# A change to a kernel

A Trainium2 kernel in raw Bass. Each change is traced through the code before it is run; then its result is given, and at the end why.

## The inputs

From the reference program:

~~~python
D_MODEL = 1024
BATCH = 1
SEQ = 512
DEPTH = 1
MEM_LEN = 256
N_HEADS_MLA = 8
QK_NOPE_DIM = 64
QK_ROPE_DIM = 32
QK_HEAD_DIM = QK_NOPE_DIM + QK_ROPE_DIM
V_HEAD_DIM = 64
Q_LORA_RANK = 3 * D_MODEL // 8
KV_LORA_RANK = D_MODEL // 4
MLA_WIDTH = N_HEADS_MLA * V_HEAD_DIM
CONV_WIDTH = D_MODEL // 2
CONV_K = 3
N_HEADS_MEM = 4
MEM_HEAD_DIM = 128
MEM_WIDTH = N_HEADS_MEM * MEM_HEAD_DIM
N_BRANCH = 3
ROPE_BASE = 10000.0
Q_BLOCK = 128
EPS = 1e-6
IN_SIZES = (Q_LORA_RANK, KV_LORA_RANK, QK_ROPE_DIM,
            CONV_WIDTH, CONV_WIDTH, CONV_WIDTH,
            MEM_WIDTH,
            MLA_WIDTH, CONV_WIDTH, MEM_WIDTH,
            N_BRANCH * D_MODEL)
IN_WIDTH = sum(IN_SIZES)
HEAD_DIM = 64
N_FOX_HEADS = 8
N_DIL_HEADS = 8
FOX_WIDTH = N_FOX_HEADS * HEAD_DIM
DIL_WIDTH = N_DIL_HEADS * HEAD_DIM
MIX_WIDTH = FOX_WIDTH + DIL_WIDTH
IN_WIDTH_2 = 3 * FOX_WIDTH + N_FOX_HEADS + 3 * DIL_WIDTH
DILATION_PATTERNS = ((128, 1), (512, 4), (2048, 16))
RMS_EPS = 1e-6
def setup_inputs(seed=0):
    out = dict(first_inputs(seed))
    for name, value in second_inputs(seed + 1).items():
        if name != "x":
            out[name + "_2"] = value
    return out
def setup_inputs(seed=0):
    import zlib
    import numpy as np
    out = dict(_drawn_inputs(seed))
    spreads = {}
    factors = {'q_norm_g': 5.464,
     'kv_norm_g': 4.503,
     'q_head_g': 5.471,
     'k_head_g': 5.435,
     'mem_norm_g': 4.305,
     'mem_q_g': 5.167,
     'mem_k_g': 5.284,
     'conv_b': 3.089,
     'norm1_g_2': 4.041,
     'b_forget_2': 50.408,
     'norm2_g_2': 2.898}
    for name, (base, spread) in spreads.items():
        noise = np.random.default_rng([zlib.crc32(name.encode()), seed]).standard_normal(out[name].shape)
        drawn = base * np.exp(spread * noise) if base else spread * noise
        out[name] = __import__('jax').numpy.asarray(drawn.astype(out[name].dtype))
    for name, factor in factors.items():
        out[name] = (out[name] * factor).astype(out[name].dtype)
    return out
~~~

## The kernel

This version passes the check below. Parts that the changes do not touch are left out, as marked.

~~~python
from contextlib import ExitStack
import numpy as np
import concourse.bass as bass
from concourse import mybir
F32 = mybir.dt.float32
F32R = mybir.dt.float32r
BF16 = mybir.dt.bfloat16
U32 = mybir.dt.uint32
I32 = mybir.dt.int32
ALU = mybir.AluOpType
ACT = mybir.ActivationFunctionType
AX = mybir.AxisListType
P = 128
D = 1024
KD = D // P
T = 512
TB = T // P
MEM = 256
MB = MEM // P
HEADS = 8
QL, KVL = 3, 2
NOPE, ROPE = 64, 32
QKD = NOPE + ROPE
HALF = ROPE // 2
DH = 64
MEM_HEADS = 4
EPS = 1e-6
ATT2 = 16
TOPK = 16
# ... lines 30 to 40 stand in the diff
PEER_HEADS = 8
NKEYS = 128
NEG = -1e30
BIG = 3.0e38
COLS = {}
_n = 0
for _name, _k in (("norm", 8), ("qn", 3), ("kvn", 2), ("qh", 1), ("kh", 1), ("cw", 12), ("cb", 4), ("memn", 8),
                  ("mq", 1), ("mk", 1), ("bg", 24), ("norm1", 8), ("norm2", 8), ("bf", 1), ("invf", 1), ("eps", 1)):
    COLS[_name] = _n
    _n += _k
NCOLS = _n
CN = {}
_n = 0
for _name, _k in (("ident", 128), ("negid", 128), ("ones", 128), ("rot", 128), ("iota", 128), ("iota16", 16),
                  ("msf", 128), ("mtf", 128), ("msd", 512), ("mtd", 512), ("cnt", 512)):
    CN[_name] = _n
    _n += _k
NCONST = _n
NKEEP = CN["msf"]
LOADS = []
PROJ = []
STEPS = []
TEMPS = {}
POST_OF = []
def build_schedule():
    if STEPS:
        return
    def load(kind, i, n):
        LOADS.append((kind, i, n))
        return len(LOADS) - 1
    def proj(kind, i, loads, temp=False):
        n = len(PROJ)
        PROJ.append((kind, i, loads))
        if temp:
            TEMPS[n] = len(TEMPS)
            POST_OF.append(None)
        STEPS.append(("proj", n))
        return n
    posts = [0]
    def post(kind, i, ns):
        posts[0] += 1
        for n in ns:
            POST_OF[TEMPS[n]] = posts[0]
        STEPS.append(("post", kind, i, ns, posts[0]))
    def tile(kind, i, k, m, temp=False):
        return proj(kind, i, [load(kind, i, k * m)], temp)
    def pre_q(h):
        tile("uq", h, QL, QKD)
    def pre_k(h):
        tile("uk", h, KVL, NOPE)
    conv_ns = []
    def conv_part(c):
        conv_ns.append(tile("conv", c, KD, P, True))
        if c % 4 == 3:
            post("conv", c // 4, conv_ns[-4:])
# ... lines 96 to 108 left out
    L = load("uv", 0, KVL * 512)
# ... lines 110 to 209 left out
    for f in range(KD):
        post("res", f, [tile("wo", f, KD, P, True)])
        STEPS.append(("square", "x2", f))
        if f:
            STEPS.append(("sum", "x2", f - 1))
# ... lines 215 to 250 left out
    for f in range(KD):
        post("res2", f, [tile("wo2", f, KD, P, True)])
        STEPS.append(("square", "h2", f))
        if f:
            STEPS.append(("sum", "h2", f - 1))
# ... lines 256 to 264 left out
def norm_shape(key):
    if key in ("x", "x2", "h2"):
        return KD, D, T
    if key == "mem":
        return KD, D, MEM
# ... lines 270 to 278 left out
def program(nc, t_in, out):
    build_schedule()
    ctx = ExitStack()
    with ctx:
        def sem(name):
            return ctx.enter_context(nc.semaphore(name))
        LOW = 2 * KD * T + NKEEP + NCOLS + NCOLS % 2 + 640 + 24 + 3 * T + 2 + 2 * T
        HH = LOW + 16384
        SB = HH + 12288 + 24 * T
        def place(name, off, shape, dt):
            with nc.sbuf_tensor(name + "_before", [P, off], F32) if off else ExitStack():
                with nc.sbuf_tensor(name, [P] + shape, dt) as buffer:
                    return buffer
        low = place("low", 0, [LOW], F32)
        blocks = place("blocks", LOW, [SB - LOW], F32)
        TAIL = LOW + 16384 + 4096
        staged = place("staged", LOW, [16384], F32)
        tail = place("tail", TAIL, [SB - TAIL], F32)
# ... lines 297 to 319 left out
        row_no = expert_no[DENSE]
        row_gate = expert_gate[DENSE]
        hidden_no = region(o + 2 * P * TB, P).bitcast(U32)
        o += 3 * T + 2
        spare_off = o
        o += 2 * T
        assert o == LOW
        NW = 5
        ring = region(o, NW * 1024, NW)
        o += NW * 1024
        NE = 5
        ebuf = region(o, NE * T, NE)
        o += NE * T
        NQ = 3
        sq = region(o, NQ * T, NQ)
        o += NQ * T
        rs = region(o, T)
        o += T
        dtmp = region(o, T)
        o += T
        PT_off = o
        o += 4 * T
        mkT_off = o
        mkT = region(o, 4 * MEM, 4)
        o += 4 * MEM
        Pb = [region(o, T), region(spare_off, T), region(spare_off + T, T), region(lists_off + T, T)]
        o += T
        Q2 = region(o, 4 * T, 4)
        rtmp = region(o, T)
        cosT = region(o + T, T)
        sinT = region(o + 2 * T, T)
        qm1 = region(o + 3 * T, 2 * T, 2)
        mv_off = o + 3 * T
        o += 5 * T
        assert o <= HH
        o = HH + 12288
        oT = region(o, 12 * T, 12)
        oT_off = o
        memT = region(o + 8 * T, KD * MEM, KD)
        o += 12 * T
        R1 = o
        lat = region(o, 6 * T, 6)
        o += 6 * T
        km1_off = o
        km1 = region(o, 2 * T, 2)
        o += 2 * T
        mq = region(o, 4 * T, 4)
        K2 = region(o, 4 * T, 4)
        o += 4 * T
        zsm = lists
        memgate = lat[:, 0:4, :]
        cwork = zsm
        zc = region(lists_off + 2 * T, T + 2)
        assert o <= SB, o
        yT = region(R1, 4096, KD)
        def rt(off, n, k=None):
            return region(TAIL + off, n, k, (tail, TAIL))
        UR = rt(0, 4 * 1024, 4)
        AF = rt(8192, 4 * T, 4)
        pq = AF
        GR = rt(10240, 4 * TD, 4)
        sk = rt(12288, 2048, 16)
        cand = rt(14336, 1024)
        eq = rt(15360, 1024)
        sc = staged[:, 8192:8192 + 2 * PEER_HEADS * T].rearrange("p (i t) -> p i t", i=2 * PEER_HEADS)
        tva = rt(16384, 1024, 4).rearrange("p t (h k) -> p t h k", h=16)
        tia = rt(17408, 1024, 4).rearrange("p t (h k) -> p t h k", h=16).bitcast(U32)
        tif = rt(18432, 128)
        cs = rt(18560, 64, 4)
        ci = rt(18624, 64, 4).bitcast(U32)
        ca = rt(18688, 64).bitcast(U32)
        cbf = rt(18752, 128, 2)
        sel = rt(18880, 128, 2)
        ee = rt(19008, 512, 8)
        es = rt(19520, 16)
        assert TAIL + 19856 <= SB
        zeros = region(HH + 6144, 4 * TD)
        on_chip = staged[:, :].rearrange("p (e t) -> p e t", e=NL)
        VR = UR
        picked = rt(19856, P)
        rated = rt(19984, P)
        token = rt(20112, 4)
# ... lines 402 to 407 stand in the diff
        rows_in = region(4096, 4 * D, 4)
        VA = region(HH + 4096, TB * T).rearrange("p (t h d) -> p t h d", t=TB, h=HEADS)
        VB = region(R1, TB * T).rearrange("p (t h d) -> p t h d", t=TB, h=HEADS)
        mv = region(mv_off, MB * T, MB)
        PT = region(PT_off, 4 * T, 4)
        hh = place("h_high", HH, [KD, T], F32R)
        hl = place("h_low", 4096, [KD, T], F32R)
        B2 = [place("branch_weights0", lists_off, [2, 4 * P], F32R), place("branch_weights1", mkT_off, [2, 4 * P], F32R)]
        yl = place("y_low", R1, [KD, T], F32R)
        ol = place("o_low", oT_off, [12, T], F32R)
        oh = (place("o_high", HH + 4096, [8, T], F32R), place("o_high_mem", PT_off, [4, T], F32R))
        craw = region(oT_off, NCONST - NKEEP)
        pos_i = ebuf[:, 0, :].bitcast(I32)
        ident = const[:, CN["ident"]:CN["ident"] + P]
        ones = const[:, CN["ones"]:CN["ones"] + P]
        rot = const[:, CN["rot"]:CN["rot"] + P]
        iota = const[:, CN["iota"]:CN["iota"] + P]
        iota16 = const[:, CN["iota16"]:CN["iota16"] + 16]
        def col(name, i=0, p0=0, p1=P):
            return cols[p0:p1, COLS[name] + i:COLS[name] + i + 1]
        bank = [ctx.enter_context(nc.psum_tensor(f"bank{i}", [P, T], F32)) for i in range(8)]
        pj = [bank[0], bank[1]]
        ax = [bank[2], bank[7]]
        scb = [bank[3], bank[4], bank[5]]
        scb2 = [bank[3], bank[4], bank[5], bank[2], bank[7]]
        ob = bank[6]
        kept = nc.dram_tensor("kept_hidden", (NS, P, TD), F32, kind="Internal").ap()
        last_hidden = nc.dram_tensor("hidden_of_last_block", (NT, P, P), F32, kind="Internal").ap()
        gates = nc.dram_tensor("gates", (NKEYS, P, TD), F32, kind="Internal").ap()
        s_x = [sem(f"x_tiles_{c}_loaded") for c in range(4)]
        s_par = sem("params_loaded")
        s_const = sem("constants_loaded")
        s_raw = sem("masks_loaded")
        s_mem = sem("mem_loaded")
        s_pos = sem("positions_loaded")
        s_cast = sem("masks_cast")
        s_init = sem("buffers_set")
        s_zset = sem("zeros_set")
        s_init2 = sem("second_block_buffers_set")
        s_w = [sem(f"weights_in_slot{i}") for i in range(NW)]
        s_proj = sem("projections_done")
        s_evac = sem("projections_evacuated")
        s_post = sem("post_steps_done")
        s_sq = sem("squares_ready")
        s_squsd = sem("squares_used")
        s_aux = sem("aux_bank_written")
        s_auxfree = [sem("aux_bank0_read"), sem("aux_bank1_read")]
        s_whi = sem("weight_high_parts")
        s_wlo = sem("weight_low_parts")
        s_hk = sem("normalised_tiles_ready")
        s_chunk = sem("value_weight_chunks_done")
        s_rs = sem("reciprocal_roots_done")
        s_norm = sem("norm_steps_done")
        s_tab = sem("rope_tables_done")
        s_rope = sem("rope_steps_done")
        s_S = sem("score_rows_done")
        s_max = sem("row_maxima_done")
# ... lines 465 to 500 left out
        s_hid = sem("hidden_done")
# ... lines 502 to 505 left out
        s_uhi = sem("u_high_parts")
# ... lines 507 to 523 left out
        pi = {(k, i): n for n, (k, i, _) in enumerate(PROJ)}
# ... lines 525 to 551 left out
        for n, (_, _, loads) in enumerate(PROJ):
# ... lines 553 to 556 left out
        for n, (kind, _, loads) in enumerate(PROJ):
# ... lines 558 to 572 left out
        def flat(u, part):
            n = UNITS[u]
            if PROJ[n][0] == "br":
                return B2[slots[n]][:, part]
            return U2[:, slots[n], part].rearrange("p k e -> p (k e)")
        H_NO = {"x": 0, "x2": 1, "h2": 2}
        parts0 = {key: sum(n for _, n in PHASES[:i]) for i, (key, _) in enumerate(PHASES)}
        def unit_size(u):
            kind = PROJ[UNITS[u]][0]
# ... lines 582 to 586 left out
        def at_least(eng, sem, value):
            if not isinstance(value, int) or value > 0:
                eng.wait_ge(sem, value)
        def rounds(eng, n, body, first=False, last=False):
            a, b = int(first), n - int(last)
# ... lines 592 to 596 left out
            if last:
# ... lines 598 to 600 left out
        def _(sp):
# ... lines 602 to 606 left out
            def weights(L):
                kind, i, n = LOADS[L]
                if L >= NW:
# ... lines 610 to 612 left out
                    else:
                        sp.wait_ge(s_proj, last_use[L - NW] + 1)
# ... lines 615 to 619 left out
            for L in range(len(LOADS)):
# ... lines 621 to 627 left out
                if LOADS[L][:2] == ("wq", 3):
                    sp.wait_ge(s_proj, pi[("wo2", KD - 1)] + 1)
                    sp.dma_start(sk, t_in["sk"]).then_inc(s_sk, 16)
            def load_u(e, slot):
                at_least(sp, s_ulo, e - 3)
                sp.dma_start(UR[:, slot, :], t_in["uT"][bass.ds(e, 1)].rearrange("s p n -> p (s n)"))\
                    .then_inc(s_u[slot], 16)
            def keep(e, slot):
                sp.wait_ge(s_gelu, e + 1)
                sp.dma_start(kept[bass.ds(e, 1)].rearrange("s p n -> p (s n)"), AF[:, slot, 0:TD])\
                    .then_inc(s_kept[slot], 16)
                sp.dma_start(last_hidden[bass.ds(e, 1)].rearrange("s p n -> p (s n)"), AF[:, slot, TD:T])\
# ... lines 640 to 644 left out
            def load_values(m, e, slot):
                at_least(sp, s_vlo, m - 3)
                sp.dma_start(VR[:, slot, :], t_in["v"][bass.ds(e, 1)].rearrange("s p n -> p (s n)"))\
                    .then_inc(s_v[slot], 16)
            def load_gates(m, e, slot):
                at_least(sp, s_act, m - 3)
                sp.dma_start(GR[:, slot, :], gates[bass.ds(e, 1)].rearrange("s p n -> p (s n)"))\
                    .then_inc(s_g[slot], 16)
            def load_kept(m, e, slot):
                at_least(sp, s_alo, m - 3)
                sp.dma_start(AF[:, slot, 0:TD], kept[bass.ds(e, 1)].rearrange("s p n -> p (s n)"))\
                    .then_inc(s_h[slot], 16)
            sp.wait_ge(s_proj, pi[("wo2", KD - 1)] + 1)
# ... lines 658 to 660 left out
            for e in range(NS, NT):
                if e == NT - 4:
# ... lines 663 to 666 left out
                if e >= NT - 4:
                    sp.wait_ge(s_ulo, e + 1)
                    load_values(e + 4 - NT, NS + e + 4 - NT, e % 4)
                sp.wait_ge(s_gelu, e + 1)
                sp.dma_start(last_hidden[e], on_chip[:, e - NS, TD:T]).then_inc(s_rest, 16)
                if e + 4 < NT:
# ... lines 673 to 687 left out
            sp.dma_start(gf, t_in["gf"].to_broadcast([P, D])).then_inc(s_gf, 16)
# ... lines 689 to 694 left out
        def _(pool):
# ... lines 696 to 698 left out
            def low_weights(u):
                kind, _, loads = PROJ[UNITS[u]]
# ... lines 701 to 769 left out
            pool.wait_ge(s_hid, NT)
# ... lines 771 to 781 left out
        def _(pe):
            mm = nc.tensor.matmul
# ... lines 784 to 786 left out
            def proj(n):
                kind, i, loads = PROJ[n]
# ... lines 789 to 797 left out
                def run(nk, m, rhs, N=T):
                    for k in range(nk):
                        last = mm(ps[0:m, 0:N], w[:, k * m:(k + 1) * m], rhs(k),
                                  start=(k == 0), stop=(k == nk - 1))
                    return last
                def split(m, nk=KD):
# ... lines 804 to 807 left out
                    for k in range(nk):
# ... lines 809 to 812 left out
                        for j, (part, x) in enumerate(((0, high), (0, x_low[:, t, :]), (1, high))):
                            last = mm(ps[0:m, :], flat(u, part)[:, k * m:(k + 1) * m], x,
                                      start=(k == 0 and j == 0), stop=(k == nk - 1 and j == 2))
                    return last
# ... lines 817 to 822 left out
                def tok(lhs, nk, chunk):
                    for k in range(nk):
                        L = loads[k // chunk]
                        last = mm(ps[:, :], lhs(k), ring[:, L % NW, (k % chunk) * T:(k % chunk + 1) * T],
                                  start=(k == 0), stop=(k == nk - 1))
                        if kind == "v2" and i % TB == TB - 1 and k % chunk == chunk - 1 and k < nk - 1:
                            last.then_inc(s_chunk, 1)
                    return last
                if kind in SPLIT:
                    last = split(QKD if kind == "kpe" else P, 4 if kind == "br" else KD)
                elif kind == "uq":
                    pe.wait_ge(s_norm, norm_no["ql"])
                    last = run(QL, QKD, lambda k: lat[:, k, :])
                elif kind == "uk":
                    pe.wait_ge(s_norm, norm_no["kvl"])
                    last = run(KVL, NOPE, lambda k: lat[:, QL + k, :])
                elif kind == "uv":
                    pe.wait_ge(s_norm, norm_no["kvl"])
                    last = tok(lambda k: lat[:, QL + k, i * P:(i + 1) * P], KVL, KVL)
                elif kind == "mk":
                    pe.wait_ge(s_norm, norm_no["mem"])
                    last = run(KD, P, lambda k: memT[:, k, :], N=MEM)
                elif kind == "mv":
                    pe.wait_ge(s_norm, norm_no["mem"])
                    last = tok(lambda k: memT[:, k, i * P:(i + 1) * P], KD, 2)
                elif kind == "wf":
                    last = run(KD, 8, normalised)
                elif kind == "v2":
                    tb = i % TB
                    last = tok(lambda k: hT[:, k, tb * P:(tb + 1) * P], KD, 2)
                last.then_inc(s_proj, 1)
            def sum_squares(key, k):
# ... lines 855 to 860 left out
                mm(ax[i % 2][0:rows, 0:N], ones[0:rows, 0:rows], sq[0:rows, j % NQ, 0:N],
# ... lines 862 to 866 left out
            def rope(h, which):
# ... lines 868 to 871 left out
                mm(ax[i % 2][0:QKD, :], rot[0:QKD, 0:QKD], src[0:QKD, h % 2, :], start=True, stop=True)\
# ... lines 873 to 887 left out
            def S(a, qb):
# ... lines 889 to 901 left out
                N = (qb + 1) * P if a >= 12 else n_keys(a) * P
                last = mm(ps[:, 0:N], q[0:K, qb * P:(qb + 1) * P], k[0:K, 0:N], start=True, stop=(a < 12))
                if 12 <= a < 20:
                    last = mm(ps[:, qb * P:N], idb, msf, start=False, stop=True)
                elif a >= 20:
                    last = mm(ps[:, 0:N], idb, msd[:, T - N:T], start=False, stop=True)
                last.then_inc(s_S, 1)
            def X(a, kb):
# ... lines 910 to 912 left out
                for qb in range(q0(a, kb) // P, TB):
                    last = nc.tensor.transpose(ps[:, qb * P:(qb + 1) * P], Pb[qb][:, kb * P:(kb + 1) * P], ident)
                last.then_inc(s_X, 1)
            def PV(a, kb):
# ... lines 917 to 922 left out
                c0, nk, slot = q0(a, kb), n_keys(a), (x_no[(a, kb)] - 1) % 4
                if HEADS <= a < 12:
                    v = mv[:, kb, (a - HEADS) * P:(a - HEADS + 1) * P]
                else:
                    pair = (a if a < HEADS else (a - 12) % 8) // 2 * 2
                    v = (VA if a < 20 else VB)[:, kb, pair:pair + 2, :].rearrange("p h d -> p (h d)")
                mm(ob[:, c0:T], v, PT[:, slot, c0:T], start=(kb == 0), stop=(kb == nk - 1)).then_inc(s_PV, 1)
            def counts():
                pe.wait_ge(s_raw, 16)
                c = CN["cnt"] - NKEEP
                for m in range(4):
                    last = nc.tensor.transpose(ob[:, (3 - m) * P:(4 - m) * P], craw[:, c + m * P:c + (m + 1) * P],
                                               ident)
                last.then_inc(s_ct, 1)
            pe.wait_ge(s_const, 16)
            for s in STEPS:
                if s[0] == "proj":
                    proj(s[1])
                elif s[0] == "norm":
                    norm(s[1])
                elif s[0] == "sum":
                    sum_squares(s[1], s[2])
                elif s[0] == "rope":
                    rope(s[1], s[2])
                elif s[0] == "S":
                    S(s[1], s[2])
                elif s[0] == "cast":
                    counts()
                elif s[0] == "X":
                    X(s[1], s[2])
                elif s[0] == "PV":
                    PV(s[1], s[2])
                elif s[0] == "keys":
                    i = s[1]
                    if i == 0:
                        pe.wait_ge(s_sk, 16)
                    pe.wait_ge(s_evac, pi[("wq", i)] + 1)
                    if i >= 4:
                        pe.wait_ge(s_qe, i - 3)
                    for tb in range(TB):
                        last = mm(bank[3 + i % 4][:, tb * P:(tb + 1) * P], pq[:, i % 4, tb * P:(tb + 1) * P],
                                  sk[:, i, :], start=True, stop=True)
                    last.then_inc(s_qs, 1)
            pe.wait_ge(s_qe, 2 * PEER_HEADS)
            pe.wait_ge(s_evac, len(PROJ))
            for tb in range(TB):
                for dh in range(2):
                    for k in range(4):
                        last = nc.tensor.transpose(bank[2 * tb + dh][:, k * P:(k + 1) * P],
                                                   xT[:, 4 * dh + k, tb * P:(tb + 1) * P], ident)
            last.then_inc(s_hx, 1)
            pe.wait_ge(s_hxc, 2)
            def hidden(e, slot):
                pe.wait_ge(s_ulo, e + 1)
# ... lines 977 to 983 stand in the diff
                pe.wait_ge(s_vlo, j + 1)
                pe.wait_ge(s_alo, j + 1)
                for tb in range(DENSE):
                    for wa, wv in ((0, 0), (0, 1), (1, 0)):
                        for dh in range(2):
                            done = mm(bank[2 + 2 * tb + dh][:, :], A2[:, slot, wa, tb * P:(tb + 1) * P],
                                      V2[slot // 2][:, slot % 2, wv, dh * T:(dh + 1) * T],
                                      start=(first and wa == wv), stop=(last and wa == 1))
                done.then_inc(s_eo, 1)
            rounds(pe, NT // 4, lambda it, _: [hidden(it * 4 + u, u) for u in range(4)], first=True)
            for q in range(4):
                outputs(q, q, first=q == 0)
            with pe.Fori(1, ROUNDS - 1) as it:
                for q in range(4):
                    outputs(it * 4 + q, q)
            for q in range(4):
                outputs(NT - 4 + q, q, last=q == 3)
        @block.scalar
        def _(act):
            chain = [0]
            table = [None]
            def A(out, in_, function, **parameters):
                if function in (ACT.Ln, ACT.Exp):
                    if table[0] != "ln_exp":
                        nc.scalar.preload_act_table_set("natural_log_exp_and_others")
                        table[0] = "ln_exp"
                elif function not in (ACT.Square, ACT.Identity, ACT.Copy):
                    table[0] = function
                return nc.scalar.activation(out, in_, function, **parameters)
            def link(ins):
                chain[0] += 1
                ins.then_inc(s_rc, 1)
                act.wait_ge(s_rc, chain[0])
            def cast():
              act.wait_ge(s_raw, 16)
              act.wait_ge(s_const, 16)
              for dst, name, n in ((msf, "msf", 128), (msd, "msd", 512)):
                c = CN[name] - NKEEP
                nc.scalar.copy(dst, craw[:, c:c + n]).then_inc(s_cast, 1)
              act.wait_ge(s_ct, 1)
              nc.scalar.copy(cnt, ob[:, :]).then_inc(s_cast, 1)
              nc.scalar.copy(idb, ident).then_inc(s_cast, 1)
            def evac(n):
                kind, i, _ = PROJ[n]
                act.wait_ge(s_proj, n + 1)
                ps = pj[n % 2]
                if n in TEMPS:
                    j = TEMPS[n]
                    dst = ebuf[:, j % NE, :]
                    if j >= NE:
                        act.wait_ge(s_post, POST_OF[j - NE])
                    if kind == "conv" and i == 0:
                        act.wait_ge(s_tab, 1)
                    if kind == "r" and i == 0:
# ... lines 1038 to 1044 left out
                    else:
                        nc.scalar.copy(dst, ps[:, :]).then_inc(s_evac, 1)
                elif kind == "lat":
                    nc.scalar.copy(lat[:, i, :], ps[:, :]).then_inc(s_evac, 1)
                elif kind == "kpe":
                    nc.scalar.copy(lat[NOPE:QKD, 5, :], ps[NOPE:QKD, :]).then_inc(s_evac, 1)
                elif kind == "uq":
                    nc.scalar.copy(qm1[0:QKD, i % 2, :], ps[0:QKD, :]).then_inc(s_evac, 1)
                elif kind == "uk":
                    if i == 0:
                        act.wait_ge(s_evac, pi[("kpe", 0)] + 1)
                    nc.scalar.copy(km1[NOPE:QKD, i % 2, :], lat[NOPE:QKD, 5, :])
                    nc.scalar.copy(km1[0:NOPE, i % 2, :], ps[0:NOPE, :]).then_inc(s_evac, 1)
                elif kind in ("uv", "v2"):
                    V = VB if i >= TB else VA
                    src = ps[:, :].rearrange("p (h d) -> p h d", h=HEADS)
                    nc.scalar.copy(V[:, i % TB], src).then_inc(s_evac, 1)
                elif kind == "gate":
                    A(memgate[:, i - 4, :], ps[:, :], ACT.Silu).then_inc(s_evac, 1)
                elif kind == "qm":
                    nc.scalar.copy(mq[:, i, :], ps[:, :]).then_inc(s_evac, 1)
                elif kind == "mk":
                    nc.scalar.copy(mkT[:, i, :], ps[:, 0:MEM]).then_inc(s_evac, 1)
                elif kind == "mv":
                    nc.scalar.copy(mv[:, i, :], ps[:, :]).then_inc(s_evac, 1)
# ... lines 1070 to 1078 left out
                else:
# ... lines 1080 to 1082 left out
                    nc.scalar.copy(pq[:, i % 4, :], ps[:, :]).then_inc(s_evac, 1)
            def high_weights(u):
                kind, _, loads = PROJ[UNITS[u]]
                n = unit_size(u)
                L = loads[0]
                act.wait_ge(s_w[L % NW], 16 * (L // NW + 1))
                if came_before[UNITS[u]] is not None:
                    act.wait_ge(s_proj, came_before[UNITS[u]] + 1)
                nc.scalar.copy(flat(u, 0)[:, 0:n], ring[:, L % NW, 0:n]).then_inc(s_whi, 1)
            def square_summed(j):
# ... lines 1093 to 1095 left out
                else:
                    act.wait_ge(s_squsd, j + 1 - sum(1 for k in sq0 if sq0[k] + norm_shape(k)[0] - 1 <= j))
# ... lines 1098 to 1165 left out
            def high_probs(a, kb):
# ... lines 1167 to 1171 left out
                nc.scalar.copy(PT[:, (x - 1) % 4, c0:T], tile_bank[("X", a, kb)][:, c0:T]).then_inc(s_Ph, 1)
# ... lines 1173 to 1177 left out
                act.wait_ge(s_sm, h + 1)
                A(ee[:, h, :], ee[:, h, :], ACT.Exp).then_inc(s_ex, 1)
            for s in STEPS:
                if s[0] == "proj":
                    evac(s[1])
                    for u in split_after.get(s[1], []):
                        high_weights(u)
                elif s[0] == "sq":
                    squares(s[1])
                elif s[0] == "square":
                    squares(s[1], [s[2]])
                elif s[0] == "norm":
                    norm(s[1])
                elif s[0] == "rope_tables":
                    rope_tables()
                elif s[0] == "cast":
                    cast()
                elif s[0] == "S":
                    E(s[1], s[2])
                elif s[0] == "X":
                    high_probs(s[1], s[2])
                elif s[0] == "post" and s[1] == "forget":
                    forget(s[3][0])
                elif s[0] == "split":
                    for k in range(s[2], s[3]):
                        if s[1] == "b":
                            act.wait_ge(s_post, post_no[(("gate", "conv", "mgate")[k // 4], k % 4)])
                            if k == 0:
                                act.wait_ge(s_zero, 16 * NKEYS // 4)
                            nc.scalar.copy(oh[k // 8][:, k % 8, :], oT[:, k, :]).then_inc(s_hh, 1)
                            continue
                        if s[1] == "y":
                            act.wait_ge(s_post, post_no[("rb", 3 * k + 2)])
                            act.wait_ge(s_proj, pi[("r", 3 * KD - 1)] + 1)
                        else:
                            act.wait_ge(s_O, O_no[12 + 2 * k + 1])
                            act.wait_ge(s_proj, pi[("qk2", ATT2 - 1)] + 1)
                        nc.scalar.copy(hh[:, k, :], (yT if s[1] == "y" else oT)[:, k, :]).then_inc(s_hh, 1)
                elif s[0] == "high_h":
                    if s[1] == "x":
                        high_weights(0)
                    for k in range(KD):
                        if k < KD - 1:
                            act.wait_ge(s_hk, (KD - 1) * H_NO[s[1]] + k + 1)
                        else:
                            act.wait_ge(s_norm, norm_no[s[1]])
                        nc.scalar.copy(hh[:, k, :], hT[:, k, :]).then_inc(s_hh, 1)
                    if s[1] == "x":
                        high_weights(1)
                elif s[0] == "keys":
                    i = s[1]
                    if i in EXP_KEYS:
                        rank_exponentials(EXP_KEYS.index(i))
                    act.wait_ge(s_qs, i + 1)
# ... lines 1232 to 1251 stand in the diff
            with_exps = max(EXP_AT.values()) // 4 * 4 + 4
            for e in range(with_exps):
                for h in EXP_AT:
                    if EXP_AT[h] == e:
                        rank_exponentials(h)
                kept_tile(e, e % 4)
            with act.Fori(with_exps // 4, NS // 4) as it:
                for u in range(4):
                    kept_tile(it * 4 + u, u)
            def high_v(j, it, slot):
                act.wait_ge(s_v[slot], it * 16 + 16)
                at_least(act, s_eo, j - 3)
                nc.scalar.copy(V2[slot // 2][:, slot % 2, 0], VR[:, slot, :]).then_inc(s_vhi, 1)
            def high_a(j, slot):
                act.wait_ge(s_act, j + 1)
                nc.scalar.copy(A2[:, slot, 0], AF[:, slot, 0:TD]).then_inc(s_ahi, 1)
            act.wait_ge(s_tk, PEER_HEADS)
            for e in range(NS, NT):
                on_chip_tile(e)
                if e >= NT - 3:
                    high_v(e + 3 - NT, 0, e + 3 - NT)
                    high_a(e + 3 - NT, e + 3 - NT)
            high_v(3, 0, 3)
            high_a(3, 3)
            with act.Fori(1, ROUNDS) as it:
                for q in range(4):
                    high_v(it * 4 + q, it, q)
                    high_a(it * 4 + q, q)
            act.wait_ge(s_gf, 16)
            for i, tb in enumerate((DENSE, 0, 1, 2)):
                if tb == DENSE:
                    act.wait_ge(s_axpy, P)
                else:
                    act.wait_ge(s_ea, 2 * tb + 2)
                if i:
                    act.wait_ge(s_fsq, i)
                A(fsq, xT[:, 2 * tb:2 * tb + 2, :].rearrange("p k n -> p (k n)"), ACT.Square,
                  scale=D ** -0.5, accum_out=fss[:, tb:tb + 1]).then_inc(s_fsq, 1)
            act.wait_ge(s_fsq, TB)
            A(fss[:, 4:4 + TB], fss[:, 0:TB], ACT.Ln, bias=col("eps")).then_inc(s_fsq, 1)
            act.wait_ge(s_fsq, TB + 1)
            A(fss[:, 8:8 + TB], fss[:, 4:4 + TB], ACT.Exp, scale=-0.5).then_inc(s_fsq, 1)
        @block.vector
        def _(dve):
            V = nc.vector
            chain = [0]
            def link(ins):
                chain[0] += 1
                ins.then_inc(s_d, 1)
                dve.wait_ge(s_d, chain[0])
            ended = {}
            def end(ins, s, name):
                ended[name] = (s, ended.pop(name, (s, 0))[1] + 1)
                ins.then_inc(s, 1)
# ... lines 1306 to 1393 left out
            def S(a, qb):
                dve.wait_ge(s_S, s_no[(a, qb)])
                N = (qb + 1) * P if a >= 12 else n_keys(a) * P
                c = 4 * (a % 2) + qb
                V.tensor_reduce(nmx[:, c:c + 1], tile_bank[("S", a, qb)][:, 0:N], AX.X, ALU.max, negate=True).then_inc(s_max, 1)
            def normalise(a, qb):
                dve.wait_ge(s_E, s_no[(a, qb)])
                N = (qb + 1) * P if a >= 12 else n_keys(a) * P
# ... lines 1402 to 1432 left out
                    end(V.tensor_tensor(oT[:, 4 + i, :], w[:, 0, :], g, ALU.mult), s_post, "s_post")
                elif kind == "gate":
                    dve.wait_ge(s_O, HEADS)
                    end(V.tensor_tensor(oT[:, i, :], oT[:, i, :], e[0], ALU.mult), s_post, "s_post")
                elif kind == "mgate":
                    dve.wait_ge(s_O, HEADS + MEM_HEADS)
                    dve.wait_ge(s_evac, pi[("gate", 7)] + 1)
                    end(V.tensor_tensor(oT[:, 8 + i, :], oT[:, 8 + i, :], memgate[:, i, :], ALU.mult), s_post, "s_post")
                elif kind == "rb":
                    f, b = i // 3, i % 3
                    if b == 0:
                        end(V.tensor_tensor(yT[:, f, :], e[0], e[1], ALU.mult), s_post, "s_post")
                    else:
                        link(V.tensor_tensor(dtmp, e[0], e[1], ALU.mult))
                        end(V.tensor_tensor(yT[:, f, :], yT[:, f, :], dtmp, ALU.add), s_post, "s_post")
                    dve.wait_ge(s_post, post_no[("rb", i)])
                elif kind in ("res", "res2"):
                    end(V.tensor_tensor(xT[:, i, :], xT[:, i, :], e[0], ALU.add), s_post, "s_post")
                else:
                    assert kind == "forget"
                    z = e[0][0:8, :]
                    z0, z1, z2 = zsm[0:8, 0, :], zsm[0:8, 1, :], zsm[0:8, 2, :]
                    link(V.tensor_scalar(z0, z, 0.0, None, ALU.max))
                    V.scalar_tensor_tensor(z1, z, 0.0, z0, ALU.min, ALU.subtract).then_inc(s_fmag, 1)
                    dve.wait_ge(s_fch, 1)
                    link(V.scalar_tensor_tensor(z0, z, 0.0, z1, ALU.min, ALU.subtract))
                    link(V.tensor_scalar(z0, z0, -1.0, None, ALU.mult))
                    link(V.memset(z1, 1.0))
                    end(V.tensor_tensor_scan(z2, z1, z0, 0.0, ALU.mult, ALU.add), s_post, "s_post")
            for s in STEPS:
                if s[0] in ("norm", "rope", "O", "post"):
                    settle()
                if s[0] == "norm":
                    norm(s[1])
                elif s[0] == "split":
                    for k in range(s[2], s[3]):
                        low_part(s[1], k)
                elif s[0] == "low_h":
                    for k in range(KD):
                        if k < KD - 2:
                            dve.wait_ge(s_chunk, 3 + k // 2 + 1)
                        else:
                            dve.wait_ge(s_proj, pi[("v2", 2 * TB - 1)] + 1)
                        low_h("x2", k)
                elif s[0] == "rope_tables":
                    rope_tables()
                elif s[0] == "rope":
                    rope(s[1], s[2])
                elif s[0] == "S":
                    S(s[1], s[2])
                elif s[0] == "W":
                    normalise(s[1], s[2])
                elif s[0] == "O":
                    O(s[1])
                elif s[0] == "post":
# ... lines 1488 to 1495 stand in the diff
                b = sc[:, i, :].rearrange("p (t k) -> p t k", t=TB)
                for tb in range(TB):
                    ins = V.max(tva[:, tb, i, 0:8], b[:, tb, :])
                link(ins)
                for tb in range(TB):
                    ins = V.max_index(tia[:, tb, i, 0:8], tva[:, tb, i, 0:8], b[:, tb, :])
                link(ins)
                for tb in range(TB):
                    ins = V.match_replace(b[:, tb, :], tva[:, tb, i, 0:8], b[:, tb, :], -BIG)
                link(ins)
                yield
                for tb in range(TB):
                    ins = V.max(tva[:, tb, i, 8:16], b[:, tb, :])
                link(ins)
                for tb in range(TB):
                    ins = V.max_index(tia[:, tb, i, 8:16], tva[:, tb, i, 8:16], b[:, tb, :])
                link(ins)
            def retrieve(h):
                for w in range(2):
                    yield from sorted_half(2 * h + w)
                    yield
                c4 = cand.rearrange("p (t a b) -> p t a b", t=TB, a=16)
                ch = cand.rearrange("p (t n) -> p t n", t=TB)
                shape = [P, TB, 16, 16]
                link(V.tensor_tensor(c4, tva[:, :, 2 * h, :].unsqueeze(3).to_broadcast(shape),
                                     tva[:, :, 2 * h + 1, :].unsqueeze(2).to_broadcast(shape), ALU.add))
                numbers = tif.rearrange("p (t w m) -> p t w m", t=TB, w=2)
                link(V.tensor_copy(numbers, tia[:, :, 2 * h:2 * h + 2, :]))
                for tb in range(TB):
                    ins = V.max(cs[:, tb, 0:8], ch[:, tb, :])
                link(ins)
                yield
                for tb in range(TB):
                    ins = V.max_index(ci[:, tb, 0:8], cs[:, tb, 0:8], ch[:, tb, :])
                link(ins)
                for tb in range(TB):
                    ins = V.match_replace(ch[:, tb, :], cs[:, tb, 0:8], ch[:, tb, :], -BIG)
                link(ins)
                yield
                for tb in range(TB):
                    ins = V.max(cs[:, tb, 8:16], ch[:, tb, :])
                link(ins)
                V.tensor_tensor(ee[:, h, :].rearrange("p (t k) -> p t k", t=TB), cs,
                                cs[:, :, 0:1].to_broadcast([P, TB, 16]), ALU.subtract).then_inc(s_sm, 1)
                for tb in range(TB):
                    ins = V.max_index(ci[:, tb, 8:16], cs[:, tb, 8:16], ch[:, tb, :])
                link(ins)
                yield
                cif = ci.rearrange("p t k -> p (t k)")
                for w in range(2):
                    if w == 0:
                        link(V.tensor_scalar(ca, cif, 4, None, ALU.logical_shift_right))
                    else:
                        link(V.tensor_scalar(ca, cif, 15, None, ALU.bitwise_and))
# ... lines 1550 to 1558 left out
                number, place = cbf[:, 0, :], cbf[:, 1, :]
                ks = slice(TOPK * h, TOPK * (h + 1))
                link(V.scalar_tensor_tensor(number, sel[:, 0, :], float(NKEYS), sel[:, 1, :], ALU.mult, ALU.add))
                for tb in range(TB):
                    part = slice(TOPK * tb, TOPK * (tb + 1))
                    ins = V.tensor_scalar(place[:, part], number[:, part], float(TD if tb < DENSE else P),
                                          token[:, tb % DENSE:tb % DENSE + 1], ALU.mult, ALU.add)
                link(ins)
                link(V.tensor_copy(expert_lists[:, 0:DENSE, ks].bitcast(U32),
                                   place[:, 0:TOPK * DENSE].rearrange("p (t k) -> p t k", t=DENSE)))
                link(V.tensor_copy(row_no[:, ks], number[:, TOPK * DENSE:]))
                link(V.tensor_copy(hidden_no[:, ks], place[:, TOPK * DENSE:]))
# ... lines 1571 to 1584 left out
            for h in range(PEER_HEADS):
                for i, _ in enumerate(retrieve(h)):
                    for _ in range(0 if h < EARLY else FIRST_LOWS_AT[i] if h == EARLY else LOWS_AT[i]):
# ... lines 1588 to 1598 left out
            with dve.Fori(lows // 4, NT // 4) as it:
                for u in range(4):
                    low_u(it * 4 + u, u)
            def gated(j, it, slot, hid):
                dve.wait_ge(s_g[slot], it * 16 + 16)
                V.tensor_tensor(AF[:, slot, 0:TD], hid, GR[:, slot, :], ALU.mult).then_inc(s_act, 1)
                dve.wait_ge(s_vhi, j + 1)
                V.tensor_tensor(V2[slot // 2][:, slot % 2, 1], VR[:, slot, :], V2[slot // 2][:, slot % 2, 0].bitcast(F32),
                                ALU.subtract).then_inc(s_vlo, 1)
                dve.wait_ge(s_ahi, j + 1)
                V.tensor_tensor(A2[:, slot, 1], AF[:, slot, 0:TD], A2[:, slot, 0].bitcast(F32), ALU.subtract)\
# ... lines 1610 to 1616 left out
            def add_row(k, g, slot):
                dve.wait_ge(s_row[slot], g * 16 + 16)
                at_least(dve, s_axpy, k)
# ... lines 1620 to 1624 left out
            for q in range(4):
                dve.wait_ge(s_gelu, NS + q + 1)
                gated(q, 0, q, on_chip[:, q, 0:TD])
            def from_chip(it, first):
                rate(it - 1)
                for q in range(4):
                    gated(it * 4 + q, it, q, on_chip[:, bass.ds(it * 4 + q, 1), 0:TD].rearrange("p s t -> p (s t)"))
                    add_row(it * 4 + (q - 4), it - 1, q)
            def from_memory(it, _):
                rate(it - 1)
                for q in range(4):
                    dve.wait_ge(s_h[q], it * 16 + (16 - 4 * NL))
                    gated(it * 4 + q, it, q, AF[:, q, 0:TD])
# ... lines 1638 to 1644 left out
            for q in range(4):
                add_row(NT - 4 + q, ROUNDS - 1, q)
            dve.wait_ge(s_eo, NT)
            for u in range(2 * DENSE):
                V.tensor_tensor(xT[:, u, :], xT[:, u, :], bank[2 + u][:, :], ALU.add).then_inc(s_ea, 1)
# ... lines 1650 to 1654 left out
def _tiles(np_, w, cols_per_tile):
    K, F = w.shape
    t = w.reshape(K // 128, 128, F // cols_per_tile, cols_per_tile).transpose(2, 1, 0, 3)
    return np_.ascontiguousarray(t).reshape(F // cols_per_tile, 128, -1)
def _rows(np_, w, per):
    K, F = w.shape
# ... lines 1661 to 1688 left out
def kernel(**inputs):
# ... lines 1690 to 1720 left out
    arrays = {
# ... lines 1722 to 1733 left out
        "sk": a["peer_subkeys_2"][0].reshape(16, 128, 128).transpose(2, 0, 1),
# ... lines 1735 to 1748 left out
~~~

## The check

Each version is built for the chip and then run in the instruction-level simulator with its race detector on. The run must end, and the outputs must be finite and agree with the reference within bounds. A version can fail by a data race, a semaphore race, a deadlock, NaN or inf, wrong values, a read of memory that it has not written, or a refusal by the build. The simulator fills memory that was never written with NaN and refuses most reads of bytes that still belong to an earlier tile.

## Change 1, to the kernel above

~~~diff
--- before.py
+++ after.py
@@ -30,11 +30,11 @@
 NT = 128
 DENSE = 3
 TD = DENSE * P
-LOWS_AT = (2, 2, 1, 1, 2, 2, 1, 1)
-FIRST_LOWS_AT = (0, 0, 0, 2, 2, 1, 1, 2)
+LOWS_AT = (1, 2, 1, 2, 1, 2, 1, 2)
+FIRST_LOWS_AT = (0, 0, 0, 1, 2, 2, 1, 2)
 EARLY = 2
 EXP_KEYS = (6, 11)
-EXP_AT = {EARLY: 5, **{h: sum(FIRST_LOWS_AT) + sum(LOWS_AT) * (h - EARLY - 1) + 10 for h in range(EARLY + 1, 8)}}
+EXP_AT = {EARLY: 5, **{h: sum(FIRST_LOWS_AT) + sum(LOWS_AT) * (h - EARLY - 1) + 9 for h in range(EARLY + 1, 8)}}
 NS = 96
 NL = NT - NS
 ROUNDS = NT // 4
@@ -402,6 +402,7 @@
         gf = staged[:, 0:D]
         fsq = staged[:, D:2 * D]
         fss = staged[:, 2 * D:2 * D + 16]
+        U4 = place("u_tiles_split", HH + 4096, [4, 2, KD, P], F32R)
         U2 = place("u_split", TAIL + 4096, [2, 2, KD, P], F32R)
         V2 = [place("v_split0", TAIL + 12288, [2, 2, D], F32R), place("v_split1", HH, [2, 2, D], F32R)]
         A2 = place("a_split", TAIL + 16384, [4, 2, TD], F32R)
@@ -977,7 +978,7 @@
                 at_least(pe, s_gelu, e - 1)
                 for k in range(KD):
                     for w, x in ((0, hh), (0, hl), (1, hh)):
-                        last = mm(bank[slot % 2][:, :], U2[:, slot % 2, w, k, :], x[:, k, :],
+                        last = mm(bank[slot % 2][:, :], U4[:, slot, w, k, :], x[:, k, :],
                                   start=(k == 0 and x is hh and w == 0), stop=(k == KD - 1 and w == 1))
                 last.then_inc(s_hid, 1)
             def outputs(j, slot, first=False, last=False):
@@ -1232,20 +1233,22 @@
                     nc.scalar.copy(sc[:, i, :], bank[3 + i % 4][:, :]).then_inc(s_qe, 1)
             def high_u(e, slot):
                 act.wait_ge(s_u[slot], (e - slot) * 4 + 16)
-                at_least(act, s_hid, e - 1)
-                nc.scalar.copy(U2[:, slot % 2, 0].rearrange("p k e -> p (k e)"), UR[:, slot, :]).then_inc(s_uhi, 1)
+                at_least(act, s_hid, e - 3)
+                nc.scalar.copy(U4[:, slot, 0].rearrange("p k e -> p (k e)"), UR[:, slot, :]).then_inc(s_uhi, 1)
             def kept_tile(e, slot):
                 act.wait_ge(s_hid, e + 1)
                 at_least(act, s_kept[slot], (e - slot) * 8)
                 A(AF[:, slot, :], bank[slot % 2][:, :], ACT.Gelu).then_inc(s_gelu, 1)
-                high_u(e + 2, (slot + 2) % 4)
+                high_u(e + 3, (slot + 3) % 4)
             def on_chip_tile(e):
                 act.wait_ge(s_hid, e + 1)
                 A(on_chip[:, e - NS, :], bank[e % 2][:, :], ACT.Gelu).then_inc(s_gelu, 1)
-                if e + 2 < NT:
-                    high_u(e + 2, (e + 2) % 4)
+                if e + 3 < NT:
+                    high_u(e + 3, (e + 3) % 4)
             high_u(0, 0)
             high_u(1, 1)
+            act.wait_ge(s_proj, len(PROJ))
+            high_u(2, 2)
             act.wait_ge(s_hx, 1)
             for b in range(8):
                 nc.scalar.copy(xT[:, b, :], bank[b][:, :]).then_inc(s_hxc, 1)
@@ -1488,8 +1491,8 @@
                     post(s[1], s[2], s[3])
             def low_u(e, slot):
                 dve.wait_ge(s_uhi, e + 1)
-                V.tensor_tensor(U2[:, slot % 2, 1].rearrange("p k e -> p (k e)"), UR[:, slot, :],
-                                U2[:, slot % 2, 0].rearrange("p k e -> p (k e)").bitcast(F32),
+                V.tensor_tensor(U4[:, slot, 1].rearrange("p k e -> p (k e)"), UR[:, slot, :],
+                                U4[:, slot, 0].rearrange("p k e -> p (k e)").bitcast(F32),
                                 ALU.subtract).then_inc(s_ulo, 1)
             def sorted_half(i):
                 dve.wait_ge(s_qe, i + 1)
~~~

### Trace

**Step 1. The diff, hunk by hunk.**
1. `LOWS_AT`, `FIRST_LOWS_AT` and the `EXP_AT` constant change; they set where `low_u` and `rank_exponentials` fall.
2. `U4` is placed at float offset `HH + 4096`, shape `[4, 2, KD, P]`, F32R. `U2` stays.
3. `hidden` on PE reads `U4[:, slot, w, k, :]` in place of `U2[:, slot % 2, ...]`.
4. `high_u` waits `s_hid` at e - 3 instead of e - 1 and writes `U4[:, slot, 0]`. `kept_tile` and `on_chip_tile` run it three tiles ahead. A wait on `s_proj` and `high_u(2, 2)` are added.
5. `low_u` on DVE writes `U4[:, slot, 1]` and reads `U4[:, slot, 0]` and `UR[:, slot, :]`.

**Step 2. Counts in hunk 1.** `FIRST_LOWS_AT` sums to 0+0+0+1+2+2+1+2 = 8 and `LOWS_AT` to 12. Before, they were 0+0+0+2+2+1+1+2 = 8 and 12, so the total 8 + 5*12 = 68 is unchanged and divisible by 4. `s_sm` for a head is raised after yields 0 to 5 of `retrieve`. For h = 2 the lows issued by then are 0+0+0+1+2+2 = 5, and `EXP_AT[2]` = 5. `kept_tile(4)`, just before it, needs `s_hid` >= 5, hence `s_ulo` >= 5: met. For h = 3 the lows are 8 + (1+2+1+2+1+2) = 17, and `EXP_AT[3]` = 8 + 9 = 17. `kept_tile(16)` needs `s_ulo` >= 17: met exactly. For h = 7 both give 8 + 48 + 9 = 65.
In the other direction, DVE's 17th low needs `s_uhi` >= 17. With a lead of three, ACT has by tile 17 issued `high_u` up to 19, so `s_uhi` reaches 20. No cycle appears; the constants match the new lead.

**Step 3. Semaphore depth in hunk 4.** `high_u(e)` reuses a four-deep slot last read by `hidden(e - 4)`, which raises `s_hid` to e - 3. The wait `at_least(act, s_hid, e - 3)` is the right number for four slots. At e = 4 it wants 1, and `kept_tile(1)`, which issues it, has already waited for 2. The load count for e = 4, slot 0 is 4*4 + 16 = 32, the second load of that slot. In the loop, e + 3 with slot (u + 3) % 4 keeps e - slot a multiple of 4. The last call is `on_chip_tile(124)`, giving `high_u(127, 3)`. The counts hold.

**Step 4. Can the new `s_proj` wait hang?** `act.wait_ge(s_proj, len(PROJ))` comes after ACT has walked `STEPS`. `evac(n)` already waited for `s_proj` n + 1 for each n, the last one included. It adds no dependency.

**Step 5. Where does `U4` lie?** `place` takes its offset in F32 elements. `U4` holds 4 * 2 * 8 * 128 = 8192 elements, so it covers HH+4096 to HH+12288. `HH = LOW + 16384` and `TAIL = LOW + 16384 + 4096`, so TAIL = HH + 4096. `U4` therefore covers TAIL+0 to TAIL+8192.
The neighbours: `UR = rt(0, 4 * 1024, 4)` is TAIL+0 to TAIL+4096. `U2` is TAIL+4096 to TAIL+8192 and is no longer used by this loop. `AF = rt(8192, ...)` begins just past the end. The upper edge fits, while the lower half lies on `UR`.

**Step 6. Is `UR` moved anywhere?** The diff does not touch `UR`. `load_u` still writes `UR[:, slot, :]`, and both `high_u` and `low_u` still read it. Slot by slot, from TAIL:
- `U4[0, 0]`: 0 to 1024, the same bytes as `UR` slot 0.
- `U4[0, 1]`: 1024 to 2048, `UR` slot 1.
- `U4[1, 0]`: 2048 to 3072, `UR` slot 2.
- `U4[1, 1]`: 3072 to 4096, `UR` slot 3.
- `U4[2]` and `U4[3]`: 4096 to 8192, on the old `U2`, clear of `UR`.

**Step 7. First trips.** `load_u(e, slot)` waits only `at_least(sp, s_ulo, e - 3)`, which is nothing for e = 0 to 3. The calls that start the loop are in lines left out, but any load of tile 1, 2 or 3 goes through this function.
`high_u(0, 0)` waits `s_u[0]` >= 16, then copies `UR` slot 0 onto its own bytes as F32R.
`high_u(1, 1)` waits `s_u[1]` >= 16 and `s_uhi` is its only signal. It writes `U4[1, 0]`, which is `UR` slot 2. The DMA for tile 2 writes those bytes and signals `s_u[2]`. ACT waits on `s_u[2]` only in `high_u(2, 2)`, which comes later. Could the load instead be held behind the copy? Its guard for e = 2 is no wait on `s_ulo`, and `s_uhi` is awaited by DVE. Nothing printed orders the two writes. The Trainium skill's DMA page says only the full completion count of a DMA shows that its data has landed, and here the writer does not hold that count.

**Step 8. Other pairs.** `low_u(0, 0)` waits `s_uhi` >= 1 and writes `U4[0, 1]`, which is `UR` slot 1. `high_u(1, 1)` on ACT reads `UR` slot 1 with no wait on `s_ulo`, and DVE has not waited on `s_u[1]`. The engines are independent processors, as the skill's overview says, so this is a second unordered pair.
At the end, `load_values` into `VR = UR` follows `s_ulo` >= e + 1 and meets `hidden(e)`, released by the same `s_ulo` >= e + 1.

**Step 9. Would values survive if the timing were kind?** No. In slot 0, `low_u` reads `UR[:, 0]` and `U4[:, 0, 0]`, the same bytes, so the low part becomes 0, and it is written over tile 1's weights. This is a further fault behind the races.

**Step 10. Remaining places.** PSUM use keeps `bank[slot % 2]`, with `hidden` still waiting `s_gelu` at e - 1. The matmul's operands stay F32R in SBUF, one row per partition step. `hh` ends at HH+4096, where `U4` begins, and `V2[1]` ends there too. `sc` ends at HH. None of these adds a fault.

**Step 11. Weighing.** Slot counts, lead and head placement are consistent, and no deadlock shows. `place` deliberately overlays allocations, so the printed lines give no space refusal. The overlap of `U4` slots 0 and 1 with the live `UR` is present on every schedule. Its first meetings are the tile 2 DMA against `high_u(1, 1)` and `low_u(0, 0)` against ACT's read of slot 1, both unordered. Wrong values would follow only afterwards. The forecast is a data race report in SBUF at the start of the U-tile loop.

Verdict before the run: it fails with a data race (chance of passing: 2 in 100).

### Result

The version read memory that it had not written, or went out of bounds.

~~~text
RuntimeError: Attempt to read data for sbuf tensor tail (id: 12) accessed memory that's potentially conflicting with
  - u_tiles_split (line 290, 
~~~

## Trying a fix

Step 6 found this fault: `u_tiles_split` is `U4` and `tail` holds `UR`; both start at TAIL+0. The message is cut after "line 290,". Moving `UR` to TAIL+10240..14336 separates them, but `sk`, `GR`, `VR` and `V2[0]` then need handovers.

~~~diff
--- before.py
+++ after.py
@@ -375,5 +375,5 @@
         def rt(off, n, k=None):
             return region(TAIL + off, n, k, (tail, TAIL))
-        UR = rt(0, 4 * 1024, 4)
+        UR = rt(10240, 4 * 1024, 4)
         AF = rt(8192, 4 * T, 4)
         pq = AF
@@ -396,5 +396,5 @@
         zeros = region(HH + 6144, 4 * TD)
         on_chip = staged[:, :].rearrange("p (e t) -> p e t", e=NL)
-        VR = UR
+        VR = rt(0, 4 * 1024, 4)
         picked = rt(19856, P)
         rated = rt(19984, P)
@@ -649,4 +649,5 @@
                     .then_inc(s_v[slot], 16)
             def load_gates(m, e, slot):
+                sp.wait_ge(s_ulo, NT)
                 at_least(sp, s_act, m - 3)
                 sp.dma_start(GR[:, slot, :], gates[bass.ds(e, 1)].rearrange("s p n -> p (s n)"))\
@@ -657,4 +658,5 @@
                     .then_inc(s_h[slot], 16)
             sp.wait_ge(s_proj, pi[("wo2", KD - 1)] + 1)
+            sp.wait_ge(s_qs, 2 * PEER_HEADS)
             for e in range(4):
                 load_u(e, e)
@@ -667,5 +669,5 @@
                         load_gates(q, NS + q, q)
                 if e >= NT - 4:
-                    sp.wait_ge(s_ulo, e + 1)
+                    sp.wait_ge(s_hid, e + 1)
                     load_values(e + 4 - NT, NS + e + 4 - NT, e % 4)
                 sp.wait_ge(s_gelu, e + 1)
@@ -1263,4 +1265,5 @@
                     kept_tile(it * 4 + u, u)
             def high_v(j, it, slot):
+                act.wait_ge(s_ulo, NT)
                 act.wait_ge(s_v[slot], it * 16 + 16)
                 at_least(act, s_eo, j - 3)
~~~

`UR` now lies between `AF` and `cand`. The `s_qs` wait frees `sk` first; `s_hid` frees `U4` before `VR` is loaded; `s_ulo` at NT frees `UR` before `GR` and `V2[0]` are written. `high_u(127, 3)` runs in tile 124, ahead of `high_v`, so no cycle shows. The main risk is a left-out early call of `load_gates`, where the new wait would deadlock; likely the first call stands under `e == NT - 4`. Chance of passing: 72 in 100.

The patched version passed the check.

The run confirms that `UR`, apart from `U4` and with its handovers, clears the check (not run on a chip). It cures the overlap and keeps the lead of three. It gives up overlap: all `load_u` calls wait for the keys, though only slots 2 and 3 lie on `sk`, and gate loads wait for `NT` lows, though `GR` covers only slots 0 and 1. The forecast guessed where `load_gates` is first called; no hunk was tested alone.

## Why change 1 failed

The deciding rule is the check's: most reads of bytes that still belong to another tensor are refused. `low_u(0, 0)` waits for `s_uhi` >= 1 and then reads `UR[:, 0, :]` under the old name, after `high_u(0, 0)` wrote those bytes as `U4[0, 0]`. That read is wrong on every schedule. The message does not name the reader. Before the change the split parts stood in `U2` at `TAIL + 4096`, just past `UR`.

A chip would be harmed by the code's own arithmetic (not run). `low_u(0, 0)` overwrites `UR` slot 1 with zeros. If tile 1's load had landed, `high_u(1, 1)` had read slot 1 before that, and tile 2's load has not since replaced `U4[1, 0]`, `low_u(1, 1)` subtracts tile 1's high part from zero, so tile 1's two parts cancel. Other timings give other wrong values.

The trace in hindsight. Step 11 is the false step. It ranked the tile 2 DMA against `high_u(1, 1)` and `low_u(0, 0)` against ACT's read first and held that "Wrong values would follow only afterwards". Step 9 had already found the decisive read: `low_u` reads `UR[:, 0]` and `U4[:, 0, 0]`, "the same bytes". That pair is ordered by `dve.wait_ge(s_uhi, e + 1)`, so no race is needed for it to fail. Step 9 assumed that such a read would merely return values, and never applied the ownership rule to it.

Step 9 also stopped at slot 0. The stronger harm is in `low_u(1, 1)`, which reads the slot 1 bytes that `low_u(0, 0)` replaced.

The tile 2 DMA against `high_u(1, 1)` in step 7 and `low_u(0, 0)` against ACT's read of slot 1 in step 8 are real unordered pairs by the printed waits, but were not reported. Step 8's last sentence is too wide: `load_values` meets `hidden(e)` only at e = 124, where slot 0 is `U4[0, 0]`. At e = 125 to 127 it writes bytes of `U4[0, 1]`, `U4[1, 0]` and `U4[1, 1]`, whose readers `hidden(124)` and `hidden(125)` are already finished by the `s_gelu` wait of an earlier trip. In the patched version `UR` and `U4` are disjoint; `VR` still shares bytes with `U4`, and the wait on `s_hid` orders that pair.

To carry over. When a new buffer is placed by offset under its own name, reduce its range and its neighbours' to one base, and look for a read through the old name that is ordered after a write through the new one, with no write through the old name between them. Most such reads fail the ownership check with no race needed, so weigh them beside the races.
